# FFN gate/up chunks and result-tile allocation in the seven-product fast matmul path

A Trainium2 kernel in Tile, reviewed for correctness before it was run.

## The reference

~~~python
import math
import jax, jax.numpy as jnp
from jax import lax
import numpy as np
D_MODEL = 2048
BATCH = 1
SEQ = 256
DEPTH = 2
N_HEADS = 8
HEAD_DIM = 128
ATTN_W = N_HEADS * HEAD_DIM
CONV_CH = D_MODEL // 2
CONV_K = 31
FFN_HIDDEN = ((8 * D_MODEL // 3 + 255) // 256) * 256
PLE_DIM = 256
Q_BLOCK = 128
EPS = 1e-6
IN_COLS = 2 * CONV_CH + 3 * ATTN_W + N_HEADS + 2 * D_MODEL
NEG_INF = -1e30
kernel_name = "hybrid_conformer_fox_gated_trunk"
def rmsnorm(x, g):
    xf = x.astype(jnp.float32)
    y = xf * lax.rsqrt(jnp.mean(xf * xf, axis=-1, keepdims=True) + EPS)
    return (y * g.astype(jnp.float32)).astype(x.dtype)
def layernorm(x, g, b):
    xf = x.astype(jnp.float32)
    mu = jnp.mean(xf, axis=-1, keepdims=True)
    var = jnp.mean(jnp.square(xf - mu), axis=-1, keepdims=True)
    y = (xf - mu) * lax.rsqrt(var + EPS)
    return (y * g.astype(jnp.float32) + b.astype(jnp.float32)).astype(x.dtype)
def conformer_conv(glu_in, conv_w, conv_b, ln_g, ln_b, w_conv_out):
    a, gate = jnp.split(glu_in, 2, axis=-1)
    u = a * jax.nn.sigmoid(gate)
    u = lax.conv_general_dilated(
        u, conv_w[:, None, :].astype(u.dtype),
        window_strides=(1,), padding=[(CONV_K - 1, 0)],
        dimension_numbers=("NWC", "WIO", "NWC"),
        feature_group_count=CONV_CH) + conv_b
    u = jax.nn.silu(layernorm(u, ln_g, ln_b))
    return u @ w_conv_out
def forgetting_attention(q, k, v, log_f):
    b, s, h, d = q.shape
    nb = s // Q_BLOCK
    scale = 1.0 / math.sqrt(d)
    c = jnp.cumsum(log_f, axis=1).transpose(0, 2, 1)
    q_blocks = q.reshape(b, nb, Q_BLOCK, h, d).transpose(1, 0, 2, 3, 4)
    c_blocks = c.reshape(b, h, nb, Q_BLOCK).transpose(2, 0, 1, 3)
    starts = jnp.arange(nb, dtype=jnp.int32) * Q_BLOCK
    k_pos = jnp.arange(s, dtype=jnp.int32)
    def one_block(args):
        qb, cb, start = args
        sc = jnp.einsum("bqhd,bkhd->bhqk", qb, k,
                        preferred_element_type=jnp.float32) * scale
        sc = sc + cb[..., :, None] - c[:, :, None, :]
        q_pos = start + jnp.arange(Q_BLOCK, dtype=jnp.int32)
        mask = k_pos[None, :] <= q_pos[:, None]
        sc = jnp.where(mask, sc, NEG_INF)
        pr = jax.nn.softmax(sc, axis=-1)
        return jnp.einsum("bhqk,bkhd->bqhd", pr.astype(v.dtype), v)
    out = lax.map(one_block, (q_blocks, c_blocks, starts))
    return out.transpose(1, 0, 2, 3, 4).reshape(b, s, h * d)
def setup_inputs(seed: int = 0) -> dict:
    key = jax.random.key(seed)
    ks = jax.random.split(key, 20)
    f32 = jnp.float32
    def w(k, shape, fan_in):
        return jax.random.normal(k, shape, f32) * (fan_in ** -0.5)
    def gain(k, shape):
        return 1.0 + 0.02 * jax.random.normal(k, shape, f32)
    return {
        "x": jax.random.normal(ks[0], (BATCH, SEQ, D_MODEL), f32),
        "p": jax.random.normal(ks[1], (DEPTH, BATCH, SEQ, PLE_DIM), f32),
        "norm_mix_g": gain(ks[2], (DEPTH, D_MODEL)),
        "w_in": w(ks[3], (DEPTH, D_MODEL, IN_COLS), D_MODEL),
        "b_forget": 2.0 + 0.1 * jax.random.normal(ks[4], (DEPTH, N_HEADS), f32),
        "conv_w": w(ks[5], (DEPTH, CONV_K, CONV_CH), CONV_K),
        "conv_b": 0.02 * jax.random.normal(ks[6], (DEPTH, CONV_CH), f32),
        "conv_ln_g": gain(ks[7], (DEPTH, CONV_CH)),
        "conv_ln_b": 0.02 * jax.random.normal(ks[8], (DEPTH, CONV_CH), f32),
        "w_conv_out": w(ks[9], (DEPTH, CONV_CH, D_MODEL), CONV_CH),
        "w_attn_out": w(ks[10], (DEPTH, ATTN_W, D_MODEL), ATTN_W),
        "w_out": w(ks[11], (DEPTH, D_MODEL, D_MODEL), D_MODEL),
        "norm_ffn_g": gain(ks[12], (DEPTH, D_MODEL)),
        "w_gate_up": w(ks[13], (DEPTH, D_MODEL, 2 * FFN_HIDDEN), D_MODEL),
        "w_down": w(ks[14], (DEPTH, FFN_HIDDEN, D_MODEL), FFN_HIDDEN),
        "norm_ple_g": gain(ks[15], (DEPTH, D_MODEL)),
        "w_ple_gate": w(ks[16], (DEPTH, D_MODEL, D_MODEL), D_MODEL),
        "w_ple_proj": w(ks[17], (DEPTH, PLE_DIM, D_MODEL), PLE_DIM),
        "final_g": gain(ks[18], (D_MODEL,)),
    }
def reference(x, p, norm_mix_g, w_in, b_forget, conv_w, conv_b, conv_ln_g, conv_ln_b,
              w_conv_out, w_attn_out, w_out, norm_ffn_g, w_gate_up, w_down,
              norm_ple_g, w_ple_gate, w_ple_proj, final_g):
    b, s, _ = x.shape
    split_pts = np.cumsum([2 * CONV_CH, ATTN_W, ATTN_W, ATTN_W, N_HEADS, D_MODEL]).tolist()
    for i in range(DEPTH):
        h = rmsnorm(x, norm_mix_g[i])
        proj = h @ w_in[i]
        glu_in, q, k, v, f_logit, g_conv, g_attn = jnp.split(proj, split_pts, axis=-1)
        y_conv = conformer_conv(glu_in, conv_w[i], conv_b[i], conv_ln_g[i],
                                conv_ln_b[i], w_conv_out[i])
        q = q.reshape(b, s, N_HEADS, HEAD_DIM)
        k = k.reshape(b, s, N_HEADS, HEAD_DIM)
        v = v.reshape(b, s, N_HEADS, HEAD_DIM)
        log_f = jax.nn.log_sigmoid((f_logit + b_forget[i]).astype(jnp.float32))
        y_attn = forgetting_attention(q, k, v, log_f) @ w_attn_out[i]
        merged = jax.nn.sigmoid(g_conv) * y_conv + jax.nn.sigmoid(g_attn) * y_attn
        x = x + merged @ w_out[i]
        hf = rmsnorm(x, norm_ffn_g[i])
        gate, up = jnp.split(hf @ w_gate_up[i], 2, axis=-1)
        x = x + (jax.nn.silu(gate) * up) @ w_down[i]
        hp = rmsnorm(x, norm_ple_g[i])
        x = x + jax.nn.sigmoid(hp @ w_ple_gate[i]) * (p[i] @ w_ple_proj[i])
    return rmsnorm(x, final_g)
_drawn_inputs = setup_inputs
def setup_inputs(seed=0):
    import zlib
    import numpy as np
    out = dict(_drawn_inputs(seed))
    spreads = {}
    factors = {'norm_mix_g': 4.308,
     'b_forget': 3.949,
     'conv_b': 3.081,
     'conv_ln_g': 5.787,
     'conv_ln_b': 6.8,
     'norm_ffn_g': 3.315,
     'norm_ple_g': 8.0,
     'final_g': 2.844}
    for name, (base, spread) in spreads.items():
        noise = np.random.default_rng([zlib.crc32(name.encode()), seed]).standard_normal(out[name].shape)
        drawn = base * np.exp(spread * noise) if base else spread * noise
        out[name] = __import__('jax').numpy.asarray(drawn.astype(out[name].dtype))
    for name, factor in factors.items():
        out[name] = (out[name] * factor).astype(out[name].dtype)
    return out
~~~

## The kernel before

This version passed the check below.

~~~python
import math
from collections import deque
from contextlib import ExitStack
import concourse.bass as bass
import concourse.tile as tile
from concourse import mybir
from concourse._compat import with_exitstack
from concourse.masks import make_identity
F32 = mybir.dt.float32
F32R = mybir.dt.float32r
AF = mybir.ActivationFunctionType
ALU = mybir.AluOpType
AX = mybir.AxisListType
P = 128
D = 2048
S = 256
L = 2
H = 8
HD = 128
CH = 1024
CK = 31
FF = 5632
EPS = 1e-6
NEG = -1e30
KD = D // P
KC = CH // P
N4 = D // 512
NV = 3 * KD + KC * CK + 3 * KC
FFN_PARTS = (3, 4, 4)
PAIRS = 28
WARM = 14
RAWS = 8
CONV = 7
PAUSE = 2 * CONV, lambda: None
GLU, VALUE, KEY, QUERY, GATE_A, GATE_B = (0, 2), (4, 5), (6, 8), (7, 9), 10, 14
@with_exitstack
def trunk(ctx, tc, xT, xR, pT, wI, wF, wC, wA, wOut, wGU, wD, wPG, wPP, vec, bF, gF, out):
    nc = tc.nc
    pool = lambda name, bufs, **kw: ctx.enter_context(tc.tile_pool(name=name, bufs=bufs, **kw))
    const = pool("const", 1)
    pairs = pool("pairs", PAIRS)
    raws = pool("raws", RAWS)
    whs = pool("whs", 5)
    wls = pool("wls", 5)
    tmps = pool("tmps", 4)
    keep = pool("keep", 2)
    pmm = pool("pmm", 2, space=bass.MemoryType.PSUM)
    pms = pool("pms", 4, space=bass.MemoryType.PSUM)
    act, dve, pe = nc.scalar, nc.vector, nc.tensor
    uid = iter(range(1 << 30))
    def pair(dtype=F32):
        return pairs.tile([P, 2, 512], dtype, tag="pair", name=f"pair{next(uid)}")
    def tmp():
        return tmps.tile([P, 512], F32, tag="tmp", name=f"tmp{next(uid)}")
    def small(n=2):
        return keep.tile([P, 16], F32, tag="small", name=f"small{next(uid)}", bufs=8)[:, :n]
    def bank_mm():
        return pmm.tile([P, 2, 512], F32, tag="mm", name=f"mm{next(uid)}")
    def bank_ms():
        return pms.tile([P, 512], F32, tag="ms", name=f"ms{next(uid)}")
    turns = deque()
    tasks = deque()
    background = deque()
    credit = [0]
    def run():
        for _ in range(len(turns)):
            turns.popleft()()
        if tasks:
            tasks.popleft()()
    def fill(n):
        credit[0] += n
        while background and credit[0] > 0:
            cost, op = background.popleft()
            credit[0] -= cost
            op()
        if not background:
            credit[0] = 0
    xt = const.tile([P, 2, D], F32, tag="xt", name="xt")
    vecs = const.tile([P, L * NV], F32, tag="vecs", name="vecs")
    bfs = const.tile([P, L, H], F32, tag="bfs", name="bfs")
    ident = const.tile([P, P], F32, tag="ident", name="ident")
    make_identity(nc, ident)
    ones = const.tile([P, P], F32, tag="ones", name="ones")
    nc.gpsimd.memset(ones, 1.0)
    inv_c = const.tile([P, 1], F32, tag="inv_c", name="inv_c")
    nc.gpsimd.memset(inv_c, 1.0 / CH)
    mean_c = const.tile([P, P], F32, tag="mean_c", name="mean_c")
    nc.gpsimd.memset(mean_c, 1.0 / CH)
    mhalf = const.tile([P, 2], F32, tag="mhalf", name="mhalf")
    nc.gpsimd.memset(mhalf, -0.5)
    upper = const.tile([P, S], F32, tag="upper", name="upper")
    nc.gpsimd.memset(upper, 1.0)
    nc.gpsimd.affine_select(
        out=upper[:, :P], in_=upper[:, :P], compare_op=ALU.is_ge, fill=0.0, base=0,
        pattern=[[1, P]], channel_multiplier=-1,
    )
    cmask = const.tile([P, S], F32, tag="cmask", name="cmask")
    nc.gpsimd.memset(cmask, 0.0)
    nc.gpsimd.affine_select(
        out=cmask[:, P:], in_=cmask[:, P:], compare_op=ALU.is_ge, fill=NEG, base=0,
        pattern=[[-1, P]], channel_multiplier=1,
    )
    nident = const.tile([P, P], F32R, tag="nident", name="nident")
    lf = const.tile([P, 2, P], F32, tag="lf", name="lf")
    nc.gpsimd.memset(lf, 0.0)
    def fetch(src):
        raw = raws.tile([P, 2, 512], F32, tag="raw", name=f"raw{next(uid)}")
        nc.sync.dma_start(raw.rearrange("p k n -> p (k n)"), src)
        return raw
    def split(raw):
        h = whs.tile([P, 2, 512], F32R, tag="wh", name=f"wh{next(uid)}")
        l = wls.tile([P, 2, 512], F32R, tag="wl", name=f"wl{next(uid)}")
        act.activation(h, raw, AF.Copy)
        dve.tensor_tensor(l, raw, h.bitcast(F32), op=ALU.subtract)
        recent[0] = h
        return h, l
    recent = [None]
    def fetch_first(src):
        parts = []
        keep = tc.keep_in_program_order
        for half in range(2):
            raw = raws.tile([P, 2, 512], F32, tag="raw", name=f"raw{next(uid)}")
            h = whs.tile([P, 2, 512], F32R, tag="wh", name=f"wh{next(uid)}")
            l = wls.tile([P, 2, 512], F32R, tag="wl", name=f"wl{next(uid)}")
            c = half * 1024
            if half == 0:
                for k in range(2):
                    nc.scalar.dma_start(raw[:, k, :], src[:, k * 512 : (k + 1) * 512])
                warm()
                load_x(0, 2, 4)
            else:
                nc.sync.dma_start(raw.rearrange("p k n -> p (k n)"), src[:, c : c + 1024])
            for k in range(2):
                keep(act.activation(h[:, k, :], raw[:, k, :], AF.Copy))
                keep(dve.tensor_tensor(l[:, k, :], raw[:, k, :], h[:, k, :].bitcast(F32), op=ALU.subtract))
                take(0, 2 * half + k, 2 * half + k + 1, keep)
            parts.append((h, l))
        return parts
    class Sum:
        def __init__(self, n, bank):
            self.n, self.left, self.bank = n, n, bank
        @property
        def t(self):
            return self.bank()
        def add(self, xh, xl, wh, wl):
            start = self.left == self.n
            self.left -= 1
            pe.matmul(self.t, lhsT=xh, rhs=wh, start=start, stop=False)
            pe.matmul(self.t, lhsT=xh, rhs=wl, start=False, stop=False)
            pe.matmul(self.t, lhsT=xl, rhs=wh, start=False, stop=self.left == 0)
    def once(make):
        made = []
        def get():
            if not made:
                made.append(make())
            return made[0]
        return get
    def sums_of_blocks(n1, n2=None):
        t = once(bank_mm)
        return t, Sum(n1, lambda: t()[:, 0, :]), Sum(n1 if n2 is None else n2, lambda: t()[:, 1, :])
    def plain(sums, xs, k0, parts, blocks=range(2)):
        h, l = parts
        for kk in range(2):
            for b in blocks:
                xh, xl = xs[k0 + kk]
                sums[b].add(xh(b), xl(b), h[:, kk, :], l[:, kk, :])
    def await_x(xs, ks):
        while not all(k in xs for k in ks):
            assert turns or tasks
            run()
    def chunk(groups, xs, first=False):
        n = sum(len(ks) for _, ks in groups)
        if n == 2:
            sums = [Sum(n, once(bank_ms)) for _ in range(2)]
        else:
            t, *sums = sums_of_blocks(n)
        for src, ks in groups:
            if first:
                parts = fetch_first(src)
                first = False
            else:
                parts = [split(fetch(src[:, o * 512 : (o + 2) * 512])) for o in range(0, len(ks), 2)]
            await_x(xs, ks)
            for j, p in enumerate(parts):
                plain(sums, xs, ks[2 * j], p)
            run()
            fill(CONV)
        return t() if n > 2 else [b.t for b in sums]
    def fast_chunks(fast, w1, w2, xs, ks, first, by_block=None):
        nf, nk = 2 * len(fast), 4 * len(ks)
        p1, q5, q6, q7 = (Sum(nf, once(bank_ms)) for _ in range(4))
        c1, c11, c12 = sums_of_blocks(nf + nk)
        c2, c21, c22 = sums_of_blocks(nf + nk, nk)
        if by_block is not None:
            c22 = Sum(nk, once(bank_ms))
        left = deque()
        for w, sums in ((w1, (c11, c12)), (w2, (c21, c22))):
            for g, k0 in enumerate(ks):
                for half in range(2):
                    left.append((w[len(fast) + g][:, half * 1024 : (half + 1) * 1024], sums, k0 + 2 * half))
        state = dict(quiet=True)
        def go(n=1):
            for _ in range(n):
                src, sums, k0 = left.popleft()
                parts = split(fetch(src))
                await_x(xs, (k0, k0 + 1))
                plain(sums, xs, k0, parts)
                if not state["quiet"]:
                    fill(CONV // 2 + len(left) % 2)
                    run()
        def product(to, operand, raw):
            h, l = split(raw)
            xh, xl = operand
            for kk in range(2):
                to.add(xh(kk), xl(kk), h[:, kk, :], l[:, kk, :])
        add = lambda o, a, b: dve.tensor_tensor(o, a, b, op=ALU.add)
        sub = lambda o, a, b: dve.tensor_tensor(o, a, b, op=ALU.subtract)
        u1, u2 = pair(), pair()
        for g, f in enumerate(fast):
            a11, sm = fetch(w1[g][:, :1024]), fetch(w2[g][:, :1024])
            nc.gpsimd.dma_start(sm.rearrange("p k n -> p (k n)"), w1[g][:, :1024], accum_op=ALU.add)
            a22, a12 = fetch(w2[g][:, 1024:]), fetch(w1[g][:, 1024:])
            product(p1, f(B11), a11)
            product(c21, f(N4X), a22)
            go()
            product(c11, f(B21), a12)
            if len(left) > 2 * len(ks):
                go()
            if nk == 8 and len(fast) == 1:
                run()
            product(q7, f(T3), sm)
            add(sm, sm, a22)
            product(q6, f(T2), sm)
            sub(a11, sm, a11)
            product(q5, f(M1), a11)
            add(a12, a12, sm)
            product(c12, f(B22), a12)
        act.activation(u1[:, 0, :], p1.t, AF.Copy)
        sub(u1[:, 1, :], u1[:, 0, :], q6.t)
        add(u2[:, 0, :], u1[:, 1, :], q7.t)
        add(u1[:, 1, :], u1[:, 1, :], q5.t)
        add(u2[:, 1, :], u2[:, 0, :], q5.t)
        state["quiet"] = False
        go(len(left) - 2 * len(ks))
        add(u1, u1, c1())
        first(u1)
        if by_block is None:
            go(len(left))
            sub(u2, c2(), u2)
            return u2
        go(len(left) - 4)
        held = [(split(fetch(src)), k0) for src, _, k0 in left]
        for b, c in enumerate((c21, c22)):
            for parts, k0 in held:
                plain([c, c], xs, k0, parts, [b])
            sub(u2[:, b, :], c.t, u2[:, b, :])
            by_block(b, u2)
    def by_four(w, n=N4):
        return [(w[g], range(4 * g, 4 * g + 4)) for g in range(n)]
    def halves(o, src, scale=None, done=lambda op: op):
        hi, lo = o[..., :S], o[..., S:]
        if scale is None:
            act.activation(hi, src, AF.Copy)
            dve.tensor_tensor(lo, src, hi.bitcast(F32), op=ALU.subtract)
        else:
            done(act.activation(hi, src, AF.Copy, scale=scale))
            done(dve.scalar_tensor_tensor(lo, src, scale, hi.bitcast(F32), op0=ALU.mult, op1=ALU.subtract))
    def turned(src):
        for half in range(2):
            pt = bank_ms()
            for kk in range(2):
                for b in range(2):
                    c = (2 * half + kk) * P
                    pe.transpose(pt[:, kk * S + b * P : kk * S + (b + 1) * P], src(b)[:, c : c + P], ident)
            yield half, pt.rearrange("p (k s) -> p k s", k=2)
    def by_blocks(o):
        return (lambda b: o[:, b * P : (b + 1) * P]), (lambda b: o[:, S + b * P : S + (b + 1) * P])
    B11, B12, B21, B22, M1, T2, T3, N4X = range(8)
    class Fast:
        def __init__(self):
            self.f = None
        def take(self, half, pt, gains=None):
            src = pt.rearrange("p k (b s) -> p b k s", b=2)
            if half == 0:
                self.f = [pair().rearrange("p a (n k s) -> p (a n) k s", n=2, k=2) for _ in range(2)]
            to = self.f[0][:, 2 * half : 2 * half + 2]
            if gains is None:
                act.activation(to, src, AF.Copy)
            else:
                for kk in range(2):
                    act.activation(to[:, :, kk, :], src[:, :, kk, :], AF.Copy, scale=gains[kk])
            if half == 1:
                self.make()
        def make(self):
            f = lambda n: self.f[n // 4][:, n % 4]
            sub = lambda o, a, b, op: dve.tensor_tensor(f(o), f(a), f(b), op=op)
            sub(M1, B11, B12, ALU.subtract)
            sub(T2, M1, B22, ALU.add)
            sub(T3, B22, B12, ALU.subtract)
            sub(N4X, B21, T2, ALU.subtract)
            self.h, self.l = [], []
            for t in self.f:
                h, l = (pair(F32R).rearrange("p a b -> p (a b)") for _ in range(2))
                t = t.rearrange("p n k s -> p (n k s)")
                act.activation(h, t, AF.Copy)
                dve.tensor_tensor(l, t, h.bitcast(F32), op=ALU.subtract)
                self.h.append(h.rearrange("p (n k s) -> p n k s", n=4, k=2))
                self.l.append(l.rearrange("p (n k s) -> p n k s", n=4, k=2))
            self.f = None
        def __call__(self, which):
            h, l = self.h[which // 4][:, which % 4], self.l[which // 4][:, which % 4]
            return (lambda kk: h[:, kk, :]), (lambda kk: l[:, kk, :])
        def column_tiles(self):
            for k in range(4):
                j, kk = divmod(k, 2)
                yield (
                    lambda b, j=j, kk=kk: self.h[0][:, 2 * j + b, kk, :],
                    lambda b, j=j, kk=kk: self.l[0][:, 2 * j + b, kk, :],
                )
        def both(self):
            for k in range(4):
                j, kk = divmod(k, 2)
                yield self.h[0][:, 2 * j : 2 * j + 2, kk, :], self.l[0][:, 2 * j : 2 * j + 2, kk, :]
    def operand(xs, k0, src, fast=None):
        for half, pt in turned(src):
            if fast is not None:
                fast.take(half, pt)
                continue
            o = pair(F32R)
            halves(o, pt)
            for kk in range(2):
                xs[k0 + 2 * half + kk] = by_blocks(o[:, kk, :])
        if fast is not None:
            xs.update(zip(range(k0, k0 + 4), fast.column_tiles()))
    class Norm:
        def __init__(self, gcol, fast=0):
            self.gcol, self.xs, self.tiles = gcol, {}, {}
            self.fast = [Fast() for _ in range(fast)]
            self.ss = small(8)
        def gain(self, k):
            return vecs[:, self.gcol + k : self.gcol + k + 1]
        def squares(self, n, blocks=range(2)):
            for b in blocks:
                act.activation(
                    tmp(), xt[:, b, n * 512 : (n + 1) * 512], AF.Square,
                    accum_out=self.ss[:, b * 4 + n : b * 4 + n + 1],
                )
        def turn(self, n):
            for half, pt in turned(lambda b: xt[:, b, n * 512 : (n + 1) * 512]):
                if n < len(self.fast):
                    self.fast[n].take(half, pt, [self.gain(4 * n + 2 * half + kk) for kk in range(2)])
                    if half == 1:
                        self.xs.update(zip(range(4 * n, 4 * n + 4), self.fast[n].column_tiles()))
                    continue
                o = pair(F32R)
                for kk in range(2):
                    k = 4 * n + 2 * half + kk
                    halves(o[:, kk, :], pt[:, kk, :], self.gain(k))
                    self.tiles[k] = o[:, kk, :]
                    self.xs[k] = by_blocks(self.tiles[k])
        def finish(self, blocks=2, b=0):
            if b == 0:
                self.rt = keep.tile([P, 2], F32, tag="rt", name=f"rt{next(uid)}", bufs=3)
            ms = small(blocks)
            ss = self.ss[:, 4 * b : 4 * (b + blocks)]
            dve.tensor_reduce(ms, ss.rearrange("p (b n) -> p b n", b=blocks), axis=AX.X, op=ALU.add)
            dve.tensor_scalar(ms, ms, 1.0 / D, EPS, op0=ALU.mult, op1=ALU.add)
            nc.gpsimd.tensor_tensor(self.rt[:, b : b + blocks], ms, mhalf[:, :blocks], op=ALU.pow)
        def r(self, b):
            return self.rt[:, b : b + 1]
    def advance(norm, n):
        norm.squares(n)
        turns.append(lambda: norm.turn(n))
        if n == N4 - 1:
            norm.finish()
    def rstd_c(q):
        ps = [bank_ms() for _ in range(2)]
        ms = small()
        for b in range(2):
            pe.matmul(ps[b][:, :1], lhsT=q[:, b * P : (b + 1) * P], rhs=inv_c, start=True, stop=True)
        for b in range(2):
            dve.tensor_scalar(ms[:, b : b + 1], ps[b][:, :1], EPS, None, op0=ALU.add)
        rt = small()
        nc.gpsimd.tensor_tensor(rt, ms, mhalf, op=ALU.pow)
        ps2 = bank_ms()
        dg = tmp()
        dve.tensor_scalar(dg[:, :P], ident, rt[:, 0:1], None, op0=ALU.mult)
        act.activation(dg[:, P:S], ident, AF.Copy, scale=rt[:, 1:2])
        pe.matmul(ps2[:, :S], lhsT=ones, rhs=dg[:, :S], start=True, stop=True)
        rb = keep.tile([P, S], F32, tag="lsum", name=f"rb{next(uid)}", bufs=1)
        act.activation(rb, ps2[:, :S], AF.Copy)
        return rb
    norm = Norm(0)
    xin = [pair() for _ in range(4)]
    def load_x(q, lo=0, hi=4):
        nc.sync.dma_start(
            xin[q].rearrange("p a b -> p (a b)")[:, lo * S : hi * S],
            xT[:, 4 * q + lo : 4 * q + hi, :].rearrange("p k s -> p (k s)"),
        )
    def take(q, lo=0, hi=4, done=lambda op: op):
        for k in range(lo, hi):
            if k % 2 == 0:
                o = pair(F32R)
                norm.tiles[4 * q + k], norm.tiles[4 * q + k + 1] = o[:, 0, :], o[:, 1, :]
            norm.xs[4 * q + k] = by_blocks(norm.tiles[4 * q + k])
            halves(
                norm.tiles[4 * q + k], xin[q].rearrange("p a b -> p (a b)")[:, k * S : (k + 1) * S],
                norm.gain(4 * q + k), done,
            )
    nc.sync.dma_start(vecs[:, :KD], vec[:, :KD])
    load_x(0, 0, 2)
    def warm():
        act.activation(small(), ones[:, :2], AF.Copy)
        t = bank_ms()
        for _ in range(WARM):
            pe.matmul(t[:, :P], lhsT=ones, rhs=ones, start=True, stop=True)
    def early():
        norm.fast = [Fast() for _ in range(2)]
        for q, f in enumerate(norm.fast):
            for j in range(2):
                f.take(
                    j, xin[q][:, j, :].rearrange("p (k s) -> p k s", k=2),
                    [norm.gain(4 * q + 2 * j + kk) for kk in range(2)],
                )
            norm.xs.update(zip(range(4 * q, 4 * q + 4), f.column_tiles()))
    def rest(q):
        def go():
            take(q)
            load_x(q + 1) if q < 3 else None
            turns.append(rest(q + 1) if q < 3 else lambda: late(0))
        return go
    def late(b):
        if b < 2:
            act.activation(xt[:, b, :1], recent[0][:, 0, :1], AF.Copy)
            nc.sync.dma_start(xt[:, b, :], xR[:, b, :])
            turns.append(lambda: late(b + 1))
            return
        if b == 2:
            nc.sync.dma_start(vecs[:, KD:], vec[:, KD:])
            nc.sync.dma_start(bfs, bF.rearrange("l h -> (l h)").partition_broadcast(P))
        for n in range(N4):
            norm.squares(n, [b - 2])
        if b == 2:
            turns.append(lambda: late(3))
            return
        norm.finish()
        turns.append(early)
    for i in range(L):
        base = i * NV
        g_ffn, g_ple, c_w = base + KD, base + 2 * KD, base + 3 * KD
        c_b = c_w + KC * CK
        c_lg, c_lb = c_b + KC, c_b + 2 * KC
        col = lambda n: vecs[:, n : n + 1]
        def project(c, first=False):
            return chunk(by_four(wI[i, c]), norm.xs, first)
        u, cv = [], []
        def conv_ops(cs):
            for j in range(CK):
                for c in cs:
                    def op(c=c, j=j):
                        w = col(c_w + c * CK + j)
                        if j == 0:
                            dve.tensor_scalar(
                                cv[c], u[c][:, :S], w, col(c_b + c), op0=ALU.mult, op1=ALU.add
                            )
                        else:
                            dve.scalar_tensor_tensor(
                                cv[c], u[c][:, j : j + S], w, cv[c], op0=ALU.mult, op1=ALU.add,
                            )
                    yield 1, op
        def conv_in(hh, us):
            for half, pt in turned(lambda b: us[:, b, :]):
                for kk in range(2):
                    c = len(u)
                    uc = pairs.tile([P, 2, 512], F32, tag="pair", name=f"pair{next(uid)}") if c % 3 == 0 else None
                    if uc is not None:
                        conv_in.tile = uc.rearrange("p a b -> p (a b)")
                    uc = conv_in.tile[:, (c % 3) * 320 : (c % 3) * 320 + CK - 1 + S]
                    nc.gpsimd.memset(uc[:, : CK - 1], 0.0)
                    act.activation(uc[:, CK - 1 :], pt[:, kk, :], AF.Copy)
                    u.append(uc)
                    if c % 4 == 0:
                        conv_in.out = pair()
                    cv.append(conv_in.out[:, (c % 4) // 2, (c % 2) * S : (c % 2 + 1) * S])
                c = len(u)
                background.extend(conv_ops([c - 2, c - 1]))
        for hh in range(2):
            first = i == 0 and hh == 0
            if first:
                turns.append(lambda: (load_x(1), turns.append(rest(1))))
            pa = project(GLU[hh], first)
            at, gt = pair(), pair()
            act.activation(at, pa, AF.Copy)
            pg = project(GLU[hh] + 1)
            for b in range(2):
                act.activation(gt[:, b, :], pg[:, b, :], AF.Sigmoid, scale=norm.r(b))
                dve.scalar_tensor_tensor(
                    at[:, b, :], at[:, b, :], norm.r(b), gt[:, b, :], op0=ALU.mult, op1=ALU.mult
                )
            turns.append(lambda hh=hh, at=at: conv_in(hh, at))
        wf = tmps.tile([P, KD, H], F32, tag="tmp", name=f"wf{next(uid)}")
        nc.sync.dma_start(wf, wF[i].rearrange("p (k h) -> p k h", h=H))
        wfc = tmps.tile([P, KD, 2, H], F32R, tag="tmp", name=f"wfc{next(uid)}")
        act.activation(wfc[:, :, 0, :], wf, AF.Copy)
        dve.tensor_tensor(wfc[:, :, 1, :], wf, wfc[:, :, 0, :].bitcast(F32), op=ALU.subtract)
        fls = tmp()
        chs = keep.tile([P, 512], F32R, tag="chs", name=f"chs{next(uid)}", bufs=1)
        ct = keep.tile([P, 16], F32, tag="ct", name=f"ct{next(uid)}", bufs=1)
        def logits():
            pf = bank_ms()
            lhsT = lambda k: wfc[:, k].rearrange("p a h -> p (a h)")
            for k in range(8, KD):
                pe.matmul(pf[:16, :], lhsT=lhsT(k), rhs=norm.tiles[k], start=(k == 8), stop=False)
            for k, (hi, lo) in enumerate(part for f in norm.fast for part in f.both()):
                pe.matmul(pf[:16, :S], lhsT=lhsT(k), rhs=hi, start=False, stop=False)
                pe.matmul(pf[:16, S:], lhsT=lhsT(k), rhs=lo, start=False, stop=(k == 7))
            act.activation(fls[:16, :], pf[:16, :], AF.Copy)
        def log_forget():
            pf = bank_ms()
            for b in range(2):
                for n in range(2):
                    c = b * 32 + n * 16
                    pe.transpose(
                        pf[:, c : c + 16], fls[:16, n * S + b * P : n * S + (b + 1) * P], ident[:16, :16]
                    )
            fl = small(16)
            dve.tensor_reduce(
                fl.rearrange("p (b h) -> p b h", h=H),
                pf[:, :64].rearrange("p (b m h) -> p b h m", b=2, h=H), axis=AX.X, op=ALU.add,
            )
            for b in range(2):
                dve.scalar_tensor_tensor(
                    fl[:, b * H : (b + 1) * H], fl[:, b * H : (b + 1) * H], norm.r(b), bfs[:, i, :],
                    op0=ALU.mult, op1=ALU.add,
                )
            ab = small(16)
            dve.tensor_scalar(ab, fl, -1.0, None, op0=ALU.mult)
            dve.tensor_tensor(ab, ab, fl, op=ALU.min)
            e = small(16)
            act.activation(e, ab, AF.Exp)
            z = small(16)
            dve.tensor_scalar(z, e, 2.0, None, op0=ALU.add)
            dve.reciprocal(z, z)
            dve.tensor_tensor(z, z, e, op=ALU.mult)
            z2 = small(16)
            dve.tensor_tensor(z2, z, z, op=ALU.mult)
            s = small(16)
            dve.tensor_scalar(s, z2, 1.0 / 17, 1.0 / 15, op0=ALU.mult, op1=ALU.add)
            for m in range(13, 0, -2):
                dve.tensor_tensor(s, s, z2, op=ALU.mult)
                dve.tensor_scalar(s, s, 1.0 / m, None, op0=ALU.add)
            dve.tensor_tensor(s, s, z, op=ALU.mult)
            dve.tensor_scalar(fl, fl, 0.0, None, op0=ALU.min)
            for b in range(2):
                sl = slice(b * H, (b + 1) * H)
                dve.scalar_tensor_tensor(lf[:, b, :H], s[:, sl], -2.0, fl[:, sl], op0=ALU.mult, op1=ALU.add)
        def running_sums():
            pc = bank_ms()
            pe.matmul(pc[:, :S], lhsT=lf[:, 0, :], rhs=upper, start=True, stop=False)
            pe.matmul(pc[:, P:S], lhsT=lf[:, 1, :], rhs=upper[:, :P], start=False, stop=True)
            halves(chs, pc[:, :S])
            pt0 = bank_ms()
            pe.matmul(pt0[:, :H], lhsT=upper[:, :P], rhs=lf[:, 0, :H], start=True, stop=True)
            act.activation(ct[:, :H], pt0[:, :H], AF.Copy)
            pt1 = bank_ms()
            pe.matmul(pt1[:, :H], lhsT=upper[:, P:], rhs=lf[:, 0, :H], start=True, stop=False)
            pe.matmul(pt1[:, :H], lhsT=upper[:, :P], rhs=lf[:, 1, :H], start=False, stop=True)
            act.activation(ct[:, H:], pt1[:, :H], AF.Copy)
        tasks.extend([logits, log_forget, *[lambda: None] * 3, running_sums])
        v = []
        for gq in range(2):
            pv_ = project(VALUE[gq])
            t = pair()
            for b in range(2):
                act.activation(t[:, b, :], pv_[:, b, :], AF.Copy, scale=norm.r(b))
            v.append(t)
        if i == 0:
            act.activation(nident, ident, AF.Copy, scale=-1.0)
        rq = keep.tile([P, 2], F32, tag="rq", name=f"rq{next(uid)}", bufs=1)
        dve.tensor_scalar(rq, norm.rt, 1.0 / math.sqrt(HD), None, op0=ALU.mult)
        kT, qT = {}, {}
        o_att = {}
        o_pairs = {}
        def by_column(c, to, h0, r):
            pp = project(c)
            t = pair()
            for b in range(2):
                act.activation(t[:, b, :], pp[:, b, :], AF.Copy, scale=r[:, b : b + 1])
            def turn():
                for half, pt in turned(lambda b: t[:, b, :]):
                    if half == 0:
                        turn.o = pair()
                    act.activation(turn.o[:, half, :], pt.rearrange("p k s -> p (k s)"), AF.Copy)
                    for kk in range(2):
                        to[h0 + 2 * half + kk] = turn.o[:, half, kk * S : (kk + 1) * S]
            turns.append(turn)
        def scores(hd):
            st = {}
            def sc():
                q, kt = qT[hd], kT[hd]
                st["p"] = tmp()
                for b in range(2):
                    n = (b + 1) * P
                    ps = bank_ms()
                    pe.matmul(ps[:, :n], lhsT=q[:, b * P : n], rhs=kt[:, :n], start=True, stop=False)
                    row = nident[:, hd : hd + 1].to_broadcast([P, P])
                    pe.matmul(ps[:, :n], lhsT=row, rhs=chs[:, S : S + n], start=False, stop=False)
                    pe.matmul(ps[:, :n], lhsT=row, rhs=chs[:, :n], start=False, stop=True)
                    t = st["p"][:, b * P : b * P + n]
                    dve.scalar_tensor_tensor(
                        t, ps[:, :n], ct[:, b * H + hd : b * H + hd + 1],
                        cmask[:, S - n :], op0=ALU.add, op1=ALU.add,
                    )
                    nm = small(3)
                    dve.tensor_reduce(nm[:, 0:1], t, axis=AX.X, op=ALU.max, negate=True)
                    act.activation(t, t, AF.Exp, bias=nm[:, 0:1], accum_out=nm[:, 1:2])
                    dve.reciprocal(nm[:, 2:3], nm[:, 1:2])
                    dve.tensor_scalar(t, t, nm[:, 2:3], None, op0=ALU.mult)
            def tr():
                pr = st["p"]
                pt = bank_ms()
                for n in range(3):
                    pe.transpose(pt[:, n * P : (n + 1) * P], pr[:, n * P : (n + 1) * P], ident)
                tt = tmp()
                act.activation(tt[:, : S + P], pt[:, : S + P], AF.Copy)
                st["t"] = tt
            def pv():
                tt = st["t"]
                po = bank_ms()
                vh = v[hd // 4]
                hs = slice((hd % 4) * HD, (hd % 4 + 1) * HD)
                pe.matmul(po[:, :S], lhsT=vh[:, 0, hs], rhs=tt[:, :S], start=True, stop=False)
                pe.matmul(po[:, P:S], lhsT=vh[:, 1, hs], rhs=tt[:, S : S + P], start=False, stop=True)
                if hd % 2 == 0:
                    o_pairs[hd // 2] = pair(F32R)
                o = o_pairs[hd // 2][:, hd % 2, :]
                halves(o, po[:, :S])
                o_att[hd] = by_blocks(o)
            return sc, tr, pv
        def attend(h0):
            heads = [scores(h0 + n) for n in range(4)]
            for n in range(4 + 2):
                if n >= 2:
                    tasks.append(heads[n - 2][2])
                if 1 <= n <= 4:
                    tasks.append(heads[n - 1][1])
                if n < 4:
                    tasks.append(heads[n][0])
        for hh in range(2):
            by_column(KEY[hh], kT, 4 * hh, norm.rt)
            by_column(QUERY[hh], qT, 4 * hh, rq)
            turns.append(lambda hh=hh: attend(4 * hh))
        o_conv = {}
        def conv_norm():
            sm = tmp()
            yield 1, lambda: dve.tensor_tensor(sm[:, :S], cv[0], cv[1], op=ALU.add)
            for c in range(2, KC):
                yield 1, lambda c=c: dve.tensor_tensor(sm[:, :S], sm[:, :S], cv[c], op=ALU.add)
            yield PAUSE
            ps = bank_ms()
            sq = keep.tile([P, S], F32, tag="lsum", name=f"lsum{next(uid)}", bufs=1)
            def center(c):
                if c == 0:
                    pe.matmul(ps[:, :S], lhsT=mean_c, rhs=sm[:, :S], start=True, stop=True)
                dve.scalar_tensor_tensor(cv[c], ps[:, :S], -1.0, cv[c], op0=ALU.mult, op1=ALU.add)
                if c == 0:
                    act.activation(sq, cv[c], AF.Square)
                else:
                    t = tmp()[:, :S]
                    act.activation(t, cv[c], AF.Square)
                    dve.tensor_tensor(sq, sq, t, op=ALU.add)
            for c in range(KC):
                yield 2, lambda c=c: center(c)
            r = {}
            def stat():
                r["rb"] = rstd_c(sq)
            yield PAUSE
            yield 6, stat
            def finish(c):
                t = cv[c]
                dve.tensor_tensor(t, t, r["rb"], op=ALU.mult)
                z = tmp()[:, :S]
                act.activation(z, t, AF.Sigmoid, scale=col(c_lg + c), bias=col(c_lb + c))
                dve.tensor_scalar(t, t, col(c_lg + c), col(c_lb + c), op0=ALU.mult, op1=ALU.add)
                dve.tensor_tensor(t, t, z, op=ALU.mult)
                if c % 2 == 0:
                    r["o"] = pair(F32R)
                o = r["o"][:, c % 2, :]
                halves(o, t)
                o_conv[c] = by_blocks(o)
            for c in range(KC):
                yield 4, lambda c=c: finish(c)
        def lazy(gen):
            it = gen()
            def step():
                f = next(it, None)
                if f is not None:
                    credit[0] -= f[0]
                    f[1]()
                    background.appendleft((0, step))
            return 0, step
        background.append(lazy(conv_norm))
        def sigmoids(c, nf):
            ts = []
            def gate(t):
                for b in range(2):
                    act.activation(t[:, b, :], t[:, b, :], AF.Sigmoid, scale=norm.r(b))
                ts.append(t)
            gate(fast_chunks(norm.fast[:nf], wI[i, c], wI[i, c + 1], norm.xs, range(4 * nf, KD, 4), gate))
            return ts
        def gated_by(t, pp):
            dve.tensor_tensor(t, t, pp, op=ALU.mult)
        y_att = sigmoids(GATE_B, 2) + sigmoids(GATE_B + 2, 2)
        while tasks:
            run()
        for n in range(N4):
            gated_by(y_att[n], chunk(by_four(wA[i, n], 2), o_att))
        merged = {}
        fast_merged = {0: Fast(), 3: Fast()}
        for n in range(N4):
            if n % 2 == 0:
                gate_a = sigmoids(GATE_A + n, 2)
            if n == 0:
                while background:
                    fill(9)
            t = gate_a[n % 2]
            gated_by(t, chunk(by_four(wC[i, n], 2), o_conv))
            dve.tensor_tensor(t, t, y_att[n], op=ALU.add)
            turns.append(
                lambda n=n, t=t: operand(merged, 4 * n, lambda b: t[:, b, :], fast_merged.get(n))
            )
        def residual(n, acc):
            xc = xt[:, :, n * 512 : (n + 1) * 512]
            dve.tensor_tensor(xc, xc, acc, op=ALU.add)
        norm = Norm(g_ffn, fast=2)
        def onto_x(norm, n):
            def go(y):
                residual(n, y)
                if norm is not None:
                    advance(norm, n)
            return go
        for n in range(0, N4, 2):
            by = (0, 1, 2, 3) if n == 0 else (0, 3, 1, 2)
            onto_x(norm, n + 1)(
                fast_chunks(
                    [fast_merged[g] for g in by[: 1 + n // 2]], *([wOut[i, m][g] for g in by] for m in (n, n + 1)),
                    merged, [4 * g for g in by[1 + n // 2 :]], onto_x(norm, n),
                )
            )
        after = Norm(g_ple, fast=2)
        c0 = 0
        for part, nch in enumerate(FFN_PARTS):
            hid = {}
            fast_hid = [Fast() for _ in range(nch - 2)]
            for c in range(c0, c0 + nch):
                w1, w2 = wGU[i, 2 * c], wGU[i, 2 * c + 1]
                o = pair() if c == 0 else None
                def gate(g):
                    nonlocal o
                    if o is None:
                        o = g
                    for b in range(2):
                        act.activation(o[:, b, :], g[:, b, :], AF.Silu, scale=norm.r(b))
                if c == 0:
                    gate(chunk(by_four(w1), norm.xs))
                    up = chunk(by_four(w2), norm.xs)
                else:
                    nf = 1 if c == c0 else 2
                    up = fast_chunks(norm.fast[:nf], w1, w2, norm.xs, range(4 * nf, KD, 4), gate)
                for b in range(2):
                    dve.scalar_tensor_tensor(
                        o[:, b, :], up[:, b, :], norm.r(b), o[:, b, :], op0=ALU.mult, op1=ALU.mult
                    )
                turns.append(
                    lambda c=c, o=o, hid=hid, fast=fast_hid[c - c0] if c - c0 < len(fast_hid) else None:
                    operand(hid, 4 * c, lambda b: o[:, b, :], fast)
                )
            for n in range(0, N4, 2):
                await_x(hid, (4 * c0,))
                on = after if part == len(FFN_PARTS) - 1 else None
                nf = 1 if n == 0 else len(fast_hid)
                onto_x(on, n + 1)(
                    fast_chunks(
                        fast_hid[:nf], wD[i, n][c0 : c0 + nch], wD[i, n + 1][c0 : c0 + nch], hid,
                        range(4 * (c0 + nf), 4 * (c0 + nch), 4), onto_x(on, n),
                    )
                )
            c0 += nch
            if part == len(FFN_PARTS) - 2:
                pin = tmp().rearrange("p (k s) -> p k s", k=2)
                nc.sync.dma_start(pin, pT[i])
                po = pair(F32R)
                halves(po, pin)
                ps = {k: by_blocks(po[:, k, :]) for k in range(2)}
        norm = after
        last = i == L - 1
        if last:
            gb = [pair().rearrange("p a b -> p (a b)") for _ in range(2)]
            for n in range(2):
                nc.sync.dma_start(gb[n], gF[n * 1024 : (n + 1) * 1024].partition_broadcast(P))
        after = Norm(0 if last else (i + 1) * NV, fast=0 if last else 2)
        e = []
        def embed(n, y, blocks):
            xc = xt[:, blocks, n * 512 : (n + 1) * 512]
            for b in range(2)[blocks]:
                act.activation(y[:, b, :], y[:, b, :], AF.Sigmoid, scale=norm.r(b))
            y = y[:, blocks, :]
            dve.tensor_tensor(y, y, e[n][:, blocks, :], op=ALU.mult)
            dve.tensor_tensor(xc, xc, y, op=ALU.add)
            for b in range(2)[blocks]:
                if last:
                    after.squares(n, [b])
                    if n == N4 - 1:
                        after.finish(1, b)
                    xb = xt[:, b, n * 512 : (n + 1) * 512]
                    dve.tensor_tensor(xb, xb, gb[n // 2][:, (n % 2) * 512 : (n % 2 + 1) * 512], op=ALU.mult)
        def embedded(n):
            def go(y):
                embed(n, y, slice(0, 2))
                if not last:
                    advance(after, n)
            return go
        def end(b, y):
            embed(N4 - 1, y, slice(b, b + 1))
            for o in range(0, D, 512):
                xc = xt[:, b, o : o + 512]
                if o % 1024 == 0:
                    dve.tensor_scalar(xc, xc, after.r(b), None, op0=ALU.mult)
                    nc.sync.dma_start(out[:, b, o : o + 512], xc)
                else:
                    act.activation(xc, xc, AF.Copy, scale=after.r(b))
                    nc.scalar.dma_start(out[:, b, o : o + 512], xc)
        for n in range(0, N4, 2):
            for m in range(2):
                e.append(pair())
                for b, t in enumerate(chunk([(wPP[i, n + m], range(2))], ps)):
                    act.activation(e[n + m][:, b, :], t, AF.Copy)
            ending = last and n == N4 - 2
            y = fast_chunks(
                norm.fast[: 1 + n // 2], wPG[i, n], wPG[i, n + 1], norm.xs, range(4 + 2 * n, KD, 4), embedded(n),
                by_block=end if ending else None,
            )
            if not ending:
                embedded(n + 1)(y)
        norm = after
def kernel(**inputs):
    import numpy as np
    import concourse.bacc as bacc
    from concourse.bass_utils import run_bass_kernel_spmd
    a = {k: np.asarray(v) for k, v in inputs.items()}
    def chunks(w):
        kk, n = w.shape
        return w.reshape(kk // 512, 4, P, n // 512, 512).transpose(3, 0, 2, 1, 4).reshape(n // 512, kk // 512, P, 2048)
    def cols(v):
        return v.reshape(-1, P).T
    wI, wF, wC, wA, wOut, wGU, wD, wPG, wPP, vec = ([] for _ in range(10))
    for i in range(L):
        w = a["w_in"][i]
        c = lambda lo: chunks(w[:, lo : lo + 512])[0]
        wI.append(np.stack(
            [c(lo) for lo in (0, 1024, 512, 1536, 4096, 4608, 3072, 2048, 3584, 2560)]
            + [c(5128 + 512 * n) for n in range(8)]
        ))
        wF.append(w[:, 5120:5128].reshape(KD, P, H).transpose(1, 0, 2).reshape(P, KD * H))
        wC.append(chunks(a["w_conv_out"][i]))
        wA.append(chunks(a["w_attn_out"][i]))
        wOut.append(chunks(a["w_out"][i]))
        gu = chunks(a["w_gate_up"][i])
        wGU.append(np.stack([gu[: FF // 512], gu[FF // 512 :]], 1).reshape(gu.shape))
        wD.append(chunks(a["w_down"][i]))
        wPG.append(chunks(a["w_ple_gate"][i]))
        wPP.append(a["w_ple_proj"][i].reshape(2, P, N4, 512).transpose(2, 1, 0, 3).reshape(N4, P, 1024))
        vec += [cols(a["norm_mix_g"][i]), cols(a["norm_ffn_g"][i]), cols(a["norm_ple_g"][i])]
        vec.append(a["conv_w"][i].reshape(CK, KC, P).transpose(2, 1, 0).reshape(P, KC * CK))
        vec += [cols(a["conv_b"][i]), cols(a["conv_ln_g"][i]), cols(a["conv_ln_b"][i])]
    x = a["x"].reshape(S, D)
    arrays = {
        "xT": x.reshape(S, KD, P).transpose(2, 1, 0),
        "xR": x.reshape(2, P, D).transpose(1, 0, 2),
        "pT": a["p"].reshape(L, S, 2, P).transpose(0, 3, 2, 1),
        "wI": np.stack(wI), "wF": np.stack(wF), "wC": np.stack(wC), "wA": np.stack(wA),
        "wOut": np.stack(wOut), "wGU": np.stack(wGU), "wD": np.stack(wD),
        "wPG": np.stack(wPG), "wPP": np.stack(wPP),
        "vec": np.concatenate(vec, 1), "bF": a["b_forget"], "gF": a["final_g"],
    }
    arrays = {f"in_{k}_dram": np.ascontiguousarray(v) for k, v in arrays.items()}
    nc = bacc.Bacc("TRN2", target_bir_lowering=False, num_devices=1, dynamic_dma_scratch_size=4096)
    args = [
        nc.dram_tensor(k, v.shape, mybir.dt.from_np(v.dtype), kind="ExternalInput").ap()
        for k, v in arrays.items()
    ]
    args.append(nc.dram_tensor("out_0_dram", (P, 2, D), F32, kind="ExternalOutput").ap())
    with tile.TileContext(nc) as tc:
        trunk(tc, *args)
    r = run_bass_kernel_spmd(nc, [arrays], core_ids=[0])
    got = r.results[0]["out_0_dram"]
    return np.ascontiguousarray(got.transpose(1, 0, 2).reshape(1, S, D))
~~~

## The change

The change extends the seven-product (Winograd-style) block multiplication to both fast column groups in the first gate/up chunk of FFN parts 1 and 2. Those chunks previously used one fast group and did the rest with plain three-pass products. This saves TensorE work there and makes every gate/up chunk after chunk 0 use the same setting. The result tiles `u1` and `u2` are now requested after the product loop, next to their first use.

~~~diff
--- before.py
+++ after.py
@@ -214,9 +214,8 @@
             for kk in range(2):
                 to.add(xh(kk), xl(kk), h[:, kk, :], l[:, kk, :])
         add = lambda o, a, b: dve.tensor_tensor(o, a, b, op=ALU.add)
         sub = lambda o, a, b: dve.tensor_tensor(o, a, b, op=ALU.subtract)
-        u1, u2 = pair(), pair()
         for g, f in enumerate(fast):
             a11, sm = fetch(w1[g][:, :1024]), fetch(w2[g][:, :1024])
             nc.gpsimd.dma_start(sm.rearrange("p k n -> p (k n)"), w1[g][:, :1024], accum_op=ALU.add)
             a22, a12 = fetch(w2[g][:, 1024:]), fetch(w1[g][:, 1024:])
@@ -234,8 +233,9 @@
             sub(a11, sm, a11)
             product(q5, f(M1), a11)
             add(a12, a12, sm)
             product(c12, f(B22), a12)
+        u1, u2 = pair(), pair()
         act.activation(u1[:, 0, :], p1.t, AF.Copy)
         sub(u1[:, 1, :], u1[:, 0, :], q6.t)
         add(u2[:, 0, :], u1[:, 1, :], q7.t)
         add(u1[:, 1, :], u1[:, 1, :], q5.t)
@@ -764,9 +764,9 @@
                 if c == 0:
                     gate(chunk(by_four(w1), norm.xs))
                     up = chunk(by_four(w2), norm.xs)
                 else:
-                    nf = 1 if c == c0 else 2
+                    nf = 2
                     up = fast_chunks(norm.fast[:nf], w1, w2, norm.xs, range(4 * nf, KD, 4), gate)
                 for b in range(2):
                     dve.scalar_tensor_tensor(
                         o[:, b, :], up[:, b, :], norm.r(b), o[:, b, :], op0=ALU.mult, op1=ALU.mult
~~~

## The check

The check is the build for the chip, then a run in the instruction-level simulator with its race detector on. The run must end, and the outputs must be finite and agree with the reference within bounds. The ways it can end:

A. it passes
B. a data race: two accesses to the same memory (SBUF, PSUM or DRAM) that nothing orders, a PSUM bank conflict among them
C. a semaphore race: a wait that different increments can meet, or an increment or clear that is not ordered with a wait and can change what the wait sees
D. deadlock or hang: instructions wait on each other for ever, whether the build finds the cycle, the simulator stops, or the run times out
E. NaN or inf turns up in an output or on the way
F. wrong values: finite, but they differ from the reference by more than the check allows
G. a read of memory that was never written or still holds another tile's data, or an access out of bounds
H. the build refuses the kernel: no space, an operand or instruction that the hardware rules do not allow, or a check of the builder such as low-precision accumulation
I. the chip stops the program with an error

## The review, before the run

**What differs.** `nf = 2` changes behaviour only at `c == c0` with `c0 > 0`, that is c = 3 and c = 7 in each layer. Chunk 0 takes the `chunk(...)` branch, and the other chunks already had nf = 2. The moved `u1, u2 = pair(), pair()` affects every `fast_chunks` call.

**Moved `pair()` calls.** Tile assigns a slot at a tile's first write. `u1` is first written by `act.activation(u1[:, 0, :], p1.t, AF.Copy)` and `u2` by `add(u2[:, 0, :], ...)`. Both already came after the loop, so slot order under tag `pair` is unchanged. This includes calls where `run()` inside the loop writes operand pairs. Only the `uid` numbers in the names shift, and they stay unique.

**Accumulation counts at c = 3 and 7.** `len(fast)` = 2, so `nf` inside `fast_chunks` is 4. `ks` = [8, 12], so `nk` = 8.
- `p1`, `q5`, `q6`, `q7` expect 4 adds. Each gets two `product` calls of two `kk`, which is 4.
- `c11` expects 12. It gets 4 from `product(c11, f(B21), a12)` and 8 from four plain half-groups of `w1`.
- `c12` expects 12. It gets 4 from `f(B22)` and the same 8.
- `c21` expects 12. It gets 4 from `f(N4X)` and 8 from `w2`. `c22` expects `nk` = 8 and gets 8.

Each sum therefore reaches `left == 0` on its last matmul.

**The `left` queue.** It holds 2·2·2 = 8 entries. Trip 0 takes two (7 > 4 allows the second). Trip 1 takes two (5 > 4). Four remain, all from `w2`. `go(len(left) - 2 * len(ks))` is `go(0)`, so `c1` is complete before `add(u1, u1, c1())`. `go(len(left))` then finishes `c2`.

**PSUM.** Four `ms` banks hold p1 and q5–q7, and two two-bank `mm` tiles hold c1 and c2, which is all eight banks. A turn that needed a fifth `ms` bank after all four products had started, but before their last adds, would deadlock.
- The in-loop `run()` needs `nk == 8 and len(fast) == 1`, so it does not fire here.
- `await_x` in `go` finds keys 8–15 already in `norm.xs` since chunk 0, so it runs no turn.
- `turns` is empty on entry. In part 0 the in-loop `run()` of the first `wD` call takes the turn of c = 2. In part 1 the non-quiet `go(4)` takes the turn of c = 6. `onto_x(None, ...)` appends none.
- `tasks` and `background` were drained in the mixer.

**Pair slots (28).** At c = 3 or 7 the FFN norm holds 8 for its two `Fast` objects plus 4 for column groups 2 and 3. `po` adds 1 in part 2. The previous part's hidden tiles, at most 12, have only earlier readers. The previous part's `u1`/`u2` end in `residual`. New demand is two tiles, so no slot waits on a later instruction.

**Raws and splits.** Each trip holds `a11`, `sm`, `a22`, `a12` plus a transient raw from `go`, about 5 of 8. Every `whs`/`wls` tile is consumed by the product or `plain` call that follows it. c = 4 and later already run this pattern twice per call.

**Races.** The accumulating DMA into `sm` follows a Sync DMA to the same tile. Tile tracks both and orders `add(sm, sm, a22)` after them. No new access kind appears.

**Initialised operands.** `norm = Norm(g_ffn, fast=2)` has both `Fast` objects made in `turn(0)` and `turn(1)`, before chunk 0 finishes. Chunks 1 and 2 read both objects before c = 3 does.

**Aliases.** `gate` rebinds `o = g` to `u1`, as it did at nf = 1. `up` is `u2`. The turn lambda binds `o=o` at creation.

**Numerics.** The block identity is the one used at nf = 2 elsewhere, with the high/low split kept. Eight of the ten fast gate/up chunks per layer already used two groups, so rounding error grows only slightly.

**Least trusted place.** It is the full PSUM occupancy in the two-trip loop at c = 3 and 7. It is closed by the empty `turns` and the present `norm.xs` keys. The remaining doubt is the unknown numerical margin.

Chances: A 93%, B 1%, C 0.5%, D 2%, E 0.5%, F 2%, G 0.5%, H 0.4%, I 0.1%.

Forecast: A.

## The result

The version passed the check.

## An earlier try

An earlier version of this change deadlocked:

~~~text
DeadlockException: Deadlock detected!
Tile ms1634_8309 (needed by I-8310, InstMatmult from kernel.py::274) is waiting for a slot of tag 'ms' of pool 'pms' (bufs=4); all of that tag's slots are held by ms1599_8163, ms1614_8232, ms1617_8244, ms1620_8256.
Tile wh1663_8473 (needed by I-8475, InstActivation from kernel.py::113) is waiting for a slot of tag 'wh' of pool 'whs' (bufs=5); all of that tag's slots are held by wh1632_8305, wh1638_8337, wh1641_8349, wh1649_8398, wh1660_8455.
Tile raw1696_8617 (needed by I-8618, InstDMACopy from kernel.py::108) is waiting for a slot of tag 'raw' of pool 'raws' (bufs=8); all of that tag's slots are held by raw1662_8471, raw1665_8491, raw1666_8493, raw1667_8496, raw1668_8498, raw1675_8522, raw1681_8551, raw1695_8615.
If the tiles on a line above must be live at the same time, raise bufs= for their tag or give some of them another tag.
  line 893, in kernel: with tile.TileContext(nc) as tc:
~~~

From that version to this one:

~~~diff
--- before.py
+++ after.py
@@ -778,7 +778,7 @@
             for n in range(0, N4, 2):
                 await_x(hid, (4 * c0,))
                 on = after if part == len(FFN_PARTS) - 1 else None
-                nf = len(fast_hid)
+                nf = 1 if n == 0 else len(fast_hid)
                 onto_x(on, n + 1)(
                     fast_chunks(
                         fast_hid[:nf], wD[i, n][c0 : c0 + nch], wD[i, n + 1][c0 : c0 + nch], hid,
@@ -837,7 +837,7 @@
                     act.activation(e[n + m][:, b, :], t, AF.Copy)
             ending = last and n == N4 - 2
             y = fast_chunks(
-                norm.fast, wPG[i, n], wPG[i, n + 1], norm.xs, (8, 12), embedded(n),
+                norm.fast[: 1 + n // 2], wPG[i, n], wPG[i, n + 1], norm.xs, range(4 + 2 * n, KD, 4), embedded(n),
                 by_block=end if ending else None,
             )
             if not ending:
~~~

## Which parts matter

Each of these was run through the same check:

- the change without its part at lines 218 to 218 (from `u1, u2 = pair(), pair()`) of the kernel before: passed the check
- the change without its part at lines 768 to 768 (from `nf = 1 if c == c0 else 2`) of the kernel before: passed the check

## Why

**Two trips with all PSUM in use.** At c = 3 and c = 7, `len(fast)` is now 2. Trip 0 of the loop opens `p1`, `q7`, `q6` and `q5`, which are all four `ms` slots. Their reads begin at `act.activation(u1[:, 0, :], p1.t, AF.Copy)`, after trip 1. Nothing in between may need a fifth `ms` tile.

The `run()` in `go` is off while `state["quiet"]` is true, which leaves two lines that could emit a turn there. The guard `if nk == 8 and len(fast) == 1:` is false. `await_x(xs, (k0, k0 + 1))` in `go` runs a turn only for a missing key, and chunk 0 has already awaited keys 0 to 15 of `norm.xs`. Even a pending turn would therefore stay queued until the products are read.

**The earlier try shows the slip.** It used `nf = len(fast_hid)` for the first `wD` call of a part. Names come from one counter, so the printed numbers can be counted out.
- If `a11` of trip 0 is number 1593, then `p1` is ms1599. With two `go()` calls following, `q7`, `q6` and `q5` are ms1614, ms1617 and ms1620. These are the four holders.
- Trip 1's first `go` makes raw1631, wh1632 and wl1633. The next name is ms1634, the waiter: a `pe.transpose` in `turned`, reached through `await_x`.
- That `go` is the third entry of `left`, so it needs group `c0 + 3`, whose turn was still queued.
- The later numbers, wh1649 (`c12`), wh1660 and wh1663, fit a call whose `first` creates no names. That means `on` is `None`; with two fast groups and a turn still queued, this is part 1 with n = 0.

In code order the holders are first written in trip 0, the transpose comes in trip 1, and the reads that free the holders come after the loop. The first of those reads writes `u1`, a `pair` tile. The turn's own `pair` tiles are written earlier in code order, and they need the transposes. So the transpose waits for a bank, the bank waits for its read into `u1`, and `u1` waits behind the turn's output. The message does not print that last link; it follows from first writes under one tag keeping code order. The exhausted `wh` and `raw` tags are later pile-up: wh1632 cannot be released until `plain` can read the operand that the turn writes.

**What this version does there.** `nf = 1 if n == 0 else len(fast_hid)` leaves one trip. In part 1, `ks` has three groups and `left` has 12 entries. Two are taken in the loop, both from group `c0 + 1`, which is present. The turn of `c0 + 3` is emitted in the later `go(4)`, after the reads of `p1`, `q5`, `q6` and `q7`.

**Moved `pair()` calls.** The first writes of `u1` and `u2` stay after the loop, so the order under tag `pair` does not change. The run without this part passed and so did the run without the `nf` part, so neither needs the other.

**Numerics.** At c = 3 and 7, `p1`, `q5`, `q6` and `q7` get 4 adds each, `c11`, `c12` and `c21` get 12, and `c22` gets 8. These equal their declared counts. A wrong count would misplace `stop`.

**Not settled.** The second hunk between the tries cut the PLE gate's first call back to one fast group. The counted numbers do not point at it, and the `run()` in the `wPP` chunks would already have taken the pending turn. Restoring two groups there alone was not run. The numerical margin is not shown.

## On a chip

Nothing shown ran on a chip, so neither the speed gain nor the rounding of the float32r products on silicon is known. The Trainium skill ("DMA: Bandwidth & Descriptors") says that nothing holds the bytes between an accumulating DMA's read and its write, and tells the author to wait for the earlier DMA's semaphore; for `sm` that wait is left to Tile and does not appear in the code.

## The review in hindsight

The forecast was right, and the deciding step was: "A turn that needed a fifth `ms` bank after all four products had started, but before their last adds, would deadlock." The earlier try failed with that shortage, and the review closed it for c = 3 and 7 with the `len(fast) == 1` guard and the keys already in `norm.xs`. It also placed the turn of c = 6 in the non-quiet `go(4)` of part 1, which is the turn that hung the earlier try.

One boundary is stated too early. The danger lasts until a read frees one of the banks, the first being that of `p1` into `u1`, not until the last adds. In the earlier try the slots of the trip 1 `q` operands had been released, yet the banks were still held.

The empty `turns` queue is also more than the argument needs, because present keys, the false guard and the quiet state already keep any turn out of the loop.

## What to carry to other kernels

When a loop gains a trip, list the PSUM tiles that stay open across it, then check every callback that can emit work inside it for a tile of the same tag. The same two-trip pattern passed where its operands were ready and deadlocked where the last group, `c0 + 3`, still had to be produced on demand. Follow each open bank to the read that frees it, and check whether that read's output tile is queued behind the waiting work under its own tag. Names from a single counter let a deadlock message be counted back to a loop trip.
